# A change to a kernel

A Trainium2 kernel in raw Bass. Each change is traced through the code before it is run; then its result is given, and at the end why.

## The inputs

From the reference program:

~~~python
D_MODEL = 1024
BATCH = 1
SEQ = 256
DEPTH = 1
CONV_WIDTH = 512
CONV_KERNEL = 3
N_HEADS = 8
HEAD_DIM = 64
ATTN_WIDTH = N_HEADS * HEAD_DIM
MOBA_BLOCK = 256
MOBA_TOPK = 3
QUERY_CHUNK = 32
N_GROUPS = 4
EXPERTS_PER_GROUP = 8
N_EXPERTS = N_GROUPS * EXPERTS_PER_GROUP
EXPERT_TOPK = 2
D_EXPERT = 256
LN_EPS = 1e-5
IN_COLS = 3 * CONV_WIDTH + 3 * ATTN_WIDTH + 2 * D_MODEL
SPLITS = [CONV_WIDTH, 2 * CONV_WIDTH, 3 * CONV_WIDTH,
          3 * CONV_WIDTH + ATTN_WIDTH, 3 * CONV_WIDTH + 2 * ATTN_WIDTH,
          3 * CONV_WIDTH + 3 * ATTN_WIDTH, 3 * CONV_WIDTH + 3 * ATTN_WIDTH + D_MODEL]
kernel_name = 'hybrid_conv_moba_hmoe'
_drawn_inputs = setup_inputs
def setup_inputs(seed: int = 0) -> dict:
    key = jax.random.key(seed)
    ks = jax.random.split(key, 16)
    beta = (8.0 * DEPTH) ** -0.25
    nrm = lambda k, shape, sc: jax.random.normal(k, shape, jnp.float32) * sc
    ones = lambda n: jnp.ones((n,), jnp.float32)
    col_scale = jnp.concatenate([
        ones(CONV_WIDTH), ones(CONV_WIDTH), beta * ones(CONV_WIDTH),
        ones(ATTN_WIDTH), ones(ATTN_WIDTH), beta * ones(ATTN_WIDTH), ones(2 * D_MODEL)])
    return {
        'x': nrm(ks[0], (BATCH, SEQ, D_MODEL), 1.0),
        'w_in': nrm(ks[1], (DEPTH, D_MODEL, IN_COLS), D_MODEL ** -0.5) * col_scale,
        'conv_w': nrm(ks[2], (DEPTH, CONV_KERNEL, CONV_WIDTH), CONV_KERNEL ** -0.5),
        'w_out_conv': nrm(ks[3], (DEPTH, CONV_WIDTH, D_MODEL), beta * CONV_WIDTH ** -0.5),
        'w_out_attn': nrm(ks[4], (DEPTH, ATTN_WIDTH, D_MODEL), beta * ATTN_WIDTH ** -0.5),
        'w_o': nrm(ks[5], (DEPTH, D_MODEL, D_MODEL), beta * D_MODEL ** -0.5),
        'ln1_g': 1.0 + nrm(ks[6], (DEPTH, D_MODEL), 0.02),
        'ln1_b': nrm(ks[7], (DEPTH, D_MODEL), 0.02),
        'w_router_group': nrm(ks[8], (DEPTH, D_MODEL, N_GROUPS), D_MODEL ** -0.5),
        'w_router_expert': nrm(ks[9], (DEPTH, D_MODEL, N_EXPERTS), D_MODEL ** -0.5),
        'w_gate': nrm(ks[10], (DEPTH, N_EXPERTS, D_MODEL, D_EXPERT), beta * D_MODEL ** -0.5),
        'w_up': nrm(ks[11], (DEPTH, N_EXPERTS, D_MODEL, D_EXPERT), beta * D_MODEL ** -0.5),
        'w_down': nrm(ks[12], (DEPTH, N_EXPERTS, D_EXPERT, D_MODEL), beta * D_EXPERT ** -0.5),
        'ln2_g': 1.0 + nrm(ks[13], (DEPTH, D_MODEL), 0.02),
        'ln2_b': nrm(ks[14], (DEPTH, D_MODEL), 0.02),
    }
def setup_inputs(seed=0):
    import zlib
    import numpy as np
    out = dict(_drawn_inputs(seed))
    spreads = {}
    factors = {'ln1_b': 2.755, 'ln2_g': 7.51, 'ln2_b': 7.873, 'ln1_g': 2.675}
    for name, (base, spread) in spreads.items():
        noise = np.random.default_rng([zlib.crc32(name.encode()), seed]).standard_normal(out[name].shape)
        drawn = base * np.exp(spread * noise) if base else spread * noise
        out[name] = __import__('jax').numpy.asarray(drawn.astype(out[name].dtype))
    for name, factor in factors.items():
        out[name] = (out[name] * factor).astype(out[name].dtype)
    return out
~~~

## The kernel

This version passes the check below. Parts that the changes do not touch are left out, as marked.

~~~python
import numpy as np
import concourse.bass as bass
from concourse import mybir
from contextlib import ExitStack
F32 = mybir.dt.float32
F32R = mybir.dt.float32r
BF16 = mybir.dt.bfloat16
I32 = mybir.dt.int32
ALU = mybir.AluOpType
ACT = mybir.ActivationFunctionType
AX = mybir.AxisListType
P = 128
SEQ, DM = 256, 1024
TT = SEQ // P
KC = DM // P
CW, AW = 512, 512
CC = CW // P
NH, HD = 8, 64
NG, EPG, DE = 4, 8, 256
NE = NG * EPG
FC = DE // P
QE = 4
NQ = NE // QE
SLOTS = P // QE
NL = NG + NE
EPS = 1e-5
ALPHA = 2.0 ** 0.25
SCALE = HD ** -0.5
MASKED = -1e30
MAX_ROUNDS = NQ + TT * SEQ // SLOTS
N_CONSTS = 11
N_SMALL = 16 * 7
FAR = 1000000
COL_B, COL_C, COL_X, COL_Q, COL_K, COL_V = (CW * i for i in range(6))
COL_GA = 3 * CW + 3 * AW
COL_GB = COL_GA + DM
GRP = 2 * P
NRAW, NSPL = 2, 4
HALF = 512
X1_PARTS = TT
Y_PIECES = ((4, 0, HALF), (5, HALF, HALF + HALF // 2), (6, HALF + HALF // 2, DM))
NY = len(Y_PIECES)
WARM_X, WARM_UNIT, WARM_NORM = 4, 4, 4
WARM_ROUND = 4, 3
WARM_LAST = 2, 4, 6
WARM_ROUTE = 9
KHALF = KC // 2
KPARTS = ((0, 2), (2, KHALF), (KHALF, KC))
XG_BANK = 4, 7, 5
GATE_PARTS = KPARTS
NK = len(KPARTS)
def hybrid_block(nc, x, w_in, conv_w, w_out_conv, w_out_attn, w_o, ln1_g, ln1_b,
                 w_router_group, w_router_expert, w_gate, w_up, w_down, ln2_g, ln2_b, out):
    x_v = x[0, :, :].rearrange("(t p) d -> p t d", p=P)
    out_v = out[0, :, :].rearrange("(t p) d -> p t d", p=P)
    win_v = w_in[0, :, :].rearrange("(p k) c -> p k c", k=KC)
# ... lines 57 to 68 left out
    with ctx:
        def sb(name, shape, dt=F32, where=ctx):
            return where.enter_context(nc.sbuf_tensor(name, shape, dt))
        def sem(name):
            return ctx.enter_context(nc.semaphore(name))
# ... lines 74 to 90 left out
        gcol = sb("gcol", [P, KC])
        bcol = sb("bcol", [P, KC])
# ... lines 93 to 161 left out
        xg = sb("xg", [P, KC, P], where=xg_scope)
        xg_scope.close()
        h_scope = ExitStack()
        hs = sb("hs", [P, DE], where=h_scope)
        sb("h_gap", [P, DM - DE - FC * P], where=h_scope)
        hT = sb("hT", [P, FC, P], where=h_scope)
        h_scope.close()
        ys = sb("ys", [P, DM])
        comb_scope = ExitStack()
        hot = sb("hot", [P, TT, 2, NE], where=comb_scope)
        part = sb("part", [P, TT, NE], where=comb_scope)
        share = sb("share", [P, 2, TT, NG + 1], where=comb_scope)
        comb_scope.close()
        sg_scope = ExitStack()
        sg = sb("sg", [P, DE], where=sg_scope)
        sg_scope.close()
# ... lines 178 to 184 left out
        x1p = sb("x1p", [P, TT, KC, P])
# ... lines 186 to 197 left out
        rt = sb("rt", [P, 4, TT, NL], where=rt_scope)
        top = sb("top", [P, TT, 8], where=rt_scope)
        top_id = sb("top_id", [P, TT, 8], mybir.dt.uint32, rt_scope)
        passed = sb("passed", [P, MAX_ROUNDS + 1, NQ], where=rt_scope)
        chosen = sb("chosen", [P, TT, NE], BF16, rt_scope)
# ... lines 203 to 205 left out
        before = sb("before", [P, P], BF16, route_scope)
        ones_b = sb("ones_b", [P, P], BF16, route_scope)
        zeros_b = sb("zeros_b", [P, P], BF16, route_scope)
        expert_id = sb("expert_id", [P, NE], mybir.dt.uint32, route_scope)
# ... lines 210 to 213 left out
        both = sb("both", [P, NL], where=route_scope)
        route_scope.close()
        rt_scope.close()
        offs_scope.close()
        dn_r = sb("dn_r", [P, FC, DM])
        bank = [ctx.enter_context(nc.psum_tensor(f"bank{i}", [P, HALF], F32)) for i in range(8)]
        gu = [gu0, gu1]
        raw = [raw0, raw1]
        yt = [yt0, yt1]
        dn_early = [dn_z, dn_o, dn_x, dn_r]
        NE_EARLY = len(dn_early)
        result = gu0[:, 0, 0, :, :].rearrange("p k c -> p (k c)").rearrange("p (t d) -> p t d", t=TT)
        spare = gu0[:, 0, 1, :, :].rearrange("p k c -> p (k c)")
# ... lines 227 to 290 left out
        parts_ps = sem("parts_ps")
        lT_done = sem("lT_done")
        logit_ps = sem("logit_ps")
        gexp_in = sem("gexp_in")
        gexp_done = sem("gexp_done")
        routed = sem("routed")
        offs_read = sem("offs_read")
        rank_ps = sem("rank_ps")
        rank_read = sem("rank_read")
        rounds_done = sem("rounds_done")
        quads_done = sem("quads_done")
        y_link = sem("y_link")
        rstd2_done = sem("rstd2_done")
# ... lines 304 to 312 left out
        xg_ps = sem("xg_ps")
        xg_a = sem("xg_a")
        xg_v = sem("xg_v")
# ... lines 316 to 328 left out
        NA = len(phase_a)
        PB = NA + len(lead)
        JP = KC // 2
        START = {"q": COL_Q, "k": COL_K, "v": COL_V, "cc": COL_C, "cx": COL_X, "cb": COL_B,
# ... lines 333 to 336 left out
        UNITS = 2 * len(sequence)
        U0 = 2 * PB
        UPJ = 8
        APART_AT = P // 2
        AHEAD = NSPL - 2
        UA = 12
        LAST_PROBS = UA + 3 * CC
        assert UPJ % NSPL == 0 and UNITS == U0 + UPJ * (JP - 1) + 2
        def unit(n):
            return sequence[n // 2][0], 2 * sequence[n // 2][1] + n % 2
        def evacuated(n):
            mine = ("q", "k", "v", "cc")
            on_act = unit(n)[0] in mine
            return on_act, sum((unit(m)[0] in mine) == on_act for m in range(n + 1))
        block = ctx.enter_context(nc.Block())
        @block.sync
        def _(sp):
            def load_pair(slot, kind, idx, first=False):
                s = raw_in[slot]
                dst = raw[slot][:, :].rearrange("p (k c) -> p k c", k=KC)
# ... lines 357 to 369 left out
            def load_gu(h, q, experts=range(QE), parts=range(2)):
                for c in parts:
                    for e in experts:
                        sp.dma_start(gu[h][:, e, c, :, :],
                                     (wg_v, wu_v)[c][:, bass.ds(q * QE + e, 1), :, :]).then_inc(gu_in[h], 16)
            def load_dn_early(i, rows=slice(0, FC)):
                sp.dma_start(dn_early[i][:, rows, :], wd_v[:, QE + i, rows, :]).then_inc(dn_early_in, 16)
            def load_dn_one(q, e):
                sp.dma_start(dn[:, bass.ds(e, 1), :, :],
                             wd_v[:, bass.ds(q * QE + e, 1), :, :]).then_inc(dn_in[q % 2], 16)
            def load_dn(q):
                for e in range(QE):
                    load_dn_one(q, e)
            def load_dn_cols(i, q):
                _, lo, hi = Y_PIECES[i]
                if i == 0:
                    for j in range(FC):
                        sp.dma_start(dn[:, :, j, lo:hi],
                                     wd_v[:, q * QE:(q + 1) * QE, j, lo:hi]).then_inc(dn_left_in[j], 16)
                    sp.dma_start(dn[:, :, 0, hi:DM],
                                 wd_v[:, q * QE:(q + 1) * QE, 0, hi:DM]).then_inc(dn_first_rows_in, 16)
                else:
                    sp.dma_start(dn[:, :, 1, lo:hi],
                                 wd_v[:, q * QE:(q + 1) * QE, 1, lo:hi]).then_inc(dn_cols_in[i], 16)
            def load_last_gu(c):
                for e in range(QE):
                    for i in range(2 if c and e == QE - 1 else 1):
                        ks = slice(i * KHALF, (i + 1) * KHALF) if c and e == QE - 1 else slice(0, KC)
                        sp.dma_start(gu[(NQ - 1) % 2][:, e, c, ks, :],
                                     (wg_v, wu_v)[c][:, (NQ - 1) * QE + e, ks, :]
                                     ).then_inc(last_up_end if i else last_gu_in[c][e], 16)
            for t in range(TT):
                sp.dma_start(x1[:, t, :], x_v[:, t, :]).then_inc(x_in[t], 16)
# ... lines 403 to 444 left out
            sp.wait_ge(x1p_done, TT)
            load_gu(1, 1, [0], parts=[0])
            def through(q):
                return sp.value_load(bounds[0:1, bass.ds(q, 1)], min_val=1, max_val=MAX_ROUNDS)
            sp.wait_ge(rounds_done, 1)
            over = through(1)
            sp.wait_ge(quads_done, 1)
            load_dn_early(3, slice(1, FC))
            for i, (lo, hi) in enumerate(GATE_PARTS):
                ks = slice(lo, hi)
                sp.wait_ge(gate_ps[i], over)
                sp.dma_start(gu0[:, :, 0, ks, :], wg_v[:, 2 * QE:3 * QE, ks, :]).then_inc(gate2_in, 16)
            sp.wait_ge(gu_ps, over)
            load_gu(0, 2, parts=[1])
            sp.wait_ge(y_ps, NY * over)
            load_dn(2)
            sp.wait_ge(gu_ps, through(2))
            load_gu(1, 3, parts=[0])
            sp.wait_ge(y_ps, NY * through(2))
# ... lines 464 to 487 left out
        def _(pool):
            linked = [0]
            def link(ins):
                linked[0] += 1
                ins.then_inc(pool_link, 1)
                pool.wait_ge(pool_link, linked[0])
            def const(ins):
                ins.then_inc(consts, 1)
            link(pool.memset(ident[:, :], 0.0))
            pool.affine_select(out=ident[:, :], in_=ident[:, :], compare_op=ALU.not_equal, fill=1.0,
# ... lines 498 to 552 left out
        def _(act):
            def high(n, j=None):
                pair, s, more = n // 2, n % NSPL, 0 if j is None else j
                if n % 2 == 0:
                    act.wait_ge(raw_in[pair % NRAW], more * 16 * UPJ // NRAW
                                + 32 * (pair // NRAW + (pair % NRAW > 0)))
                if n >= NSPL:
                    by_pair = n % 2 == 0 and unit(n - NSPL)[0] == "v"
                    act.wait_ge(unit_done, more * UPJ + n - NSPL + 1 + by_pair)
                act.activation(wh[:, s, :].rearrange("p (k c) -> p k c", k=KC),
                               raw[pair % NRAW][:, :].rearrange("p (k c) -> p k c", k=KC)
                               [:, :, n % 2 * P:(n % 2 + 1) * P], ACT.Copy).then_inc(hi_done, 1)
# ... lines 565 to 586 left out
            def x_high(b):
                t, g = b // 2, b % 2
                act.wait_ge(xT_ps, b + 1)
                act.activation(xh[:, g * KHALF:(g + 1) * KHALF, t * P:(t + 1) * P],
                               bank[b][:, :].rearrange("p (k s) -> p k s", k=KHALF),
                               ACT.Copy).then_inc(xh_done, 1)
            def gates(done, halves=range(2)):
                for m in halves:
                    act.wait_ge(unit_done, done + m + 1)
                    act.activation(sig[:, m, :], bank[4 + m][:, :], ACT.Sigmoid).then_inc(sig_done, 1)
            for b in range(2 * TT):
                x_high(b)
            for n in range(2):
                for h in range(2):
                    act.wait_ge(first_in[h], 16)
                    ks = slice(h * KC // 2, (h + 1) * KC // 2)
                    ins = act.activation(wh[:, n, :].rearrange("p (k c) -> p k c", k=KC)[:, ks, :],
                                         raw0[:, :].rearrange("p (k c) -> p k c", k=KC)
                                         [:, ks, n * P:(n + 1) * P], ACT.Copy)
                    ins.then_inc(hi_done if h else first_hi, 1)
            for n in range(U0):
                kind, c = unit(n)
# ... lines 609 to 616 left out
                if kind == "q":
                    act.activation(qT[:, c, :], src, ACT.Copy, scale=SCALE).then_inc(evac_a, 1)
                elif kind == "k":
                    act.activation(kT[:, c, :], src, ACT.Copy).then_inc(evac_a, 1)
# ... lines 621 to 638 left out
            def y_high(j, m):
                act.wait_ge(y_done, 2 * j + m + 1)
                act.wait_ge(unit_done, UPJ * j + U0 + m - 1)
                act.activation(yh[:, m, :], yt[m][:, :], ACT.Copy).then_inc(yh_done, 1)
# ... lines 643 to 662 left out
            act.wait_ge(neg_mean_done, 1)
            for t in range(TT):
                act.wait_ge(z_sb[t], 2)
                act.activation(x1p[:, t, :, :], zx[:, t, :].rearrange("q (p k) -> q k p", k=KC), ACT.Identity,
                               scale=rstd[:, t:t + 1], bias=neg_mean[:, t:t + 1]).then_inc(x1p_done, 1)
            def take_gathered(n):
                for i in range(NK - 1):
                    act.wait_ge(xg_ps, NK * n - (NK - 1) + i)
                    lo = KPARTS[i][0]
                    for k in range(*KPARTS[i]):
                        act.activation(xg[:, k, :], bank[XG_BANK[i]][:, (k - lo) * P:(k - lo + 1) * P], ACT.Identity,
                                       scale=gcol[:, k:k + 1], bias=bcol[:, k:k + 1]).then_inc(xg_a, 1)
            def compute(n):
                act.wait_ge(gate_ps[-1], n)
                act.activation(sg[:, :], bank[6][:, 0:DE], ACT.Sigmoid).then_inc(sg_done, 1)
                act.wait_ge(hT_ps, n)
                act.activation(hT[:, :, :], bank[4][:, 0:SEQ].rearrange("p (j s) -> p j s", j=FC),
                               ACT.Copy).then_inc(hT_done, 1)
                act.wait_ge(put_ps, n)
                act.wait_ge(bank_free[6], n + 1)
                act.activation(put[:, :], bank[7][:, SEQ:2 * SEQ], ACT.Copy).then_inc(put_done, 1)
                for i in (0, 2):
                    b, lo, hi = Y_PIECES[i]
                    act.wait_ge(y_ps, NY * n - (NY - 1) + i)
                    act.activation(ys[:, lo:hi], bank[b][:, 0:hi - lo], ACT.Copy).then_inc(y_taken[i], 1)
            act.wait_ge(gexp_in, 1)
            act.activation(e_out, e_in, ACT.Exp).then_inc(gexp_done, 1)
# ... lines 690 to 697 left out
            for t in range(TT):
                act.wait_ge(rstd2_done, t + 1)
                act.activation(by_rstd[:, t, :], ident[:, :], ACT.Copy, scale=rstd[:, t:t + 1]).then_inc(diag_done, 1)
                if t == 0:
                    act.wait_ge(diag_done, 1)
                    act.activation(by_mean[:, 0, :], by_rstd[:, 0, :], ACT.Copy,
                                   scale=moments[:, 0, 0:1]).then_inc(diag_done, 1)
            for t, b in enumerate((4, 7)):
                act.wait_ge(normed_ps[t], 1)
# ... lines 707 to 710 left out
        def _(dve):
            linked = [0]
            def link(ins):
                linked[0] += 1
                ins.then_inc(dve_link, 1)
                dve.wait_ge(dve_link, linked[0])
            def low(n, j=None):
                pair, s, more = n // 2, n % NSPL, 0 if j is None else j
                dve.wait_ge(hi_done, more * UPJ + n + 1)
                dve.tensor_tensor(wl[:, s, :].rearrange("p (k c) -> p k c", k=KC),
                                  raw[pair % NRAW][:, :].rearrange("p (k c) -> p k c", k=KC)
                                  [:, :, n % 2 * P:(n % 2 + 1) * P],
                                  wh[:, s, :].bitcast(F32).rearrange("p (k c) -> p k c", k=KC),
                                  ALU.subtract).then_inc(lo_done, 1)
            def attention(i):
                c = i // 3
                if i % 3 == 0 and c < CC:
                    for j in range(2):
# ... lines 729 to 731 left out
                        dve.scalar_tensor_tensor(
                            sc[:, j, :, :], dist[:, :, :], float(2.0 ** (-8.0 * (2 * c + j + 1) / NH)),
                            bank[j][:, 0:3 * P].rearrange("p (b k) -> p b k", b=3),
                            ALU.mult, ALU.add).then_inc(score_sb, 1)
                    for j in range(2):
                        dve.wait_ge(score_sb, 2 * c + j + 1)
# ... lines 738 to 753 left out
            def x_low(b):
                t, g = b // 2, b % 2
                ks, cols = slice(g * KHALF, (g + 1) * KHALF), slice(t * P, (t + 1) * P)
                dve.wait_ge(xh_done, b + 1)
                dve.tensor_tensor(xl[:, ks, cols], bank[b][:, :].rearrange("p (k s) -> p k s", k=KHALF),
                                  xh[:, ks, cols].bitcast(F32), ALU.subtract).then_inc(xl_done, 1)
# ... lines 760 to 773 left out
            def scale_router():
                dve.wait_ge(consts, N_CONSTS)
                dve.wait_ge(small_in, N_SMALL)
                dve.tensor_tensor(both[:, :], ident[:, 0:NL], ident[:, APART_AT:APART_AT + NL], ALU.add)
                for v, cols in ((wrg, slice(0, NG)), (wre, slice(NG, NL))):
                    for w, o in ((gcol, 0), (bcol, NL)):
                        ins = dve.tensor_tensor(wr[:, :, o + cols.start:o + cols.stop], v[:, :, :],
                                                w[:, :].unsqueeze(2).to_broadcast([P, KC, cols.stop - cols.start]),
                                                ALU.mult)
                link(ins)
                dve.tensor_reduce(rsum_b[:, :], wr[:, :, :].rearrange("p k c -> p c k"), AX.X,
                                  ALU.add).then_inc(wrb_done, 1)
# ... lines 786 to 818 left out
            def y_chunk(j, m, done):
                dve.wait_ge(unit_done, done + m + 1)
                dve.wait_ge(sig_done, 2 * j + m + 1)
                dve.tensor_tensor(sig[:, m, :], sig[:, m, :], bank[6 + m][:, :],
                                  ALU.mult).then_inc(y_link, 1)
                dve.wait_ge(y_link, 2 * j + m + 1)
                dve.tensor_tensor(yt[m][:, :], sig[:, m, 0:SEQ], sig[:, m, SEQ:2 * SEQ],
                                  ALU.add).then_inc(y_done, 1)
            def y_low(j, m):
                dve.wait_ge(yh_done, 2 * j + m + 1)
                dve.tensor_tensor(yl[:, m, :], yt[m][:, :], yh[:, m, :].bitcast(F32),
                                  ALU.subtract).then_inc(yl_done, 1)
            for m in range(2):
                y_chunk(0, m, U0 - 2)
            def add_x(t, h):
                dve.wait_ge(unit_done, U0 + UPJ)
                dve.scalar_tensor_tensor(bank[2 * t + h][:, :], x1[:, t, h * HALF:(h + 1) * HALF], ALPHA,
                                         bank[2 * t + h][:, :], ALU.mult, ALU.add).then_inc(seeded, 1)
            for j in range(JP - 1):
                for i in range(UPJ):
# ... lines 839 to 847 left out
            def variance(t):
                link(dve.bn_aggr(moments[:, t, :], stats[:, t, :, :]))
                dve.tensor_scalar(moments[:, t, 1:2], moments[:, t, 1:2], EPS, None,
                                  ALU.add).then_inc(moment_done, 1)
            dve.wait_ge(bias_ps, 1)
            dve.tensor_copy(rsum_b[:, :], bank[4][:, 0:2 * NL]).then_inc(bias_read, 1)
# ... lines 854 to 862 left out
            def take_parts(t):
                dve.wait_ge(parts_ps, t + 1)
                dve.tensor_copy(lT[:, t, :], bank[4 + t][:, 0:P]).then_inc(lT_done, 1)
# ... lines 866 to 873 left out
            def over(v, n):
                return v.unsqueeze(2).to_broadcast([P, TT, n])
            def first_max(v, key, n, top, eq, hot, scratch, op=ALU.is_equal):
                link(dve.tensor_reduce(top, v, AX.X, ALU.max))
                for t in range(TT):
                    ins = dve.scalar_tensor_tensor(eq[:, t, :], v[:, t, :], top[:, t:t + 1], key,
                                                   ALU.is_ge, ALU.mult)
                link(ins)
                link(dve.tensor_reduce(scratch, eq, AX.X, ALU.max))
                link(dve.tensor_tensor(hot, eq, over(scratch, n), op))
            logit = rt[:, 0, :, :]
            gl, el = logit[:, :, 0:NG], logit[:, :, NG:NL]
            masked = rt[:, 1, :, 0:NE]
            hot1, hot2, top1, top2 = hot[:, :, 0, :], hot[:, :, 1, :], top[:, :, 0], top[:, :, 1]
            geq, gother = (rt[:, i, :, 0:NG] for i in (2, 3))
            gtop, tmp, gsum, w1, w2 = (rs[:, i, :] for i in range(5))
            dve.wait_ge(logit_ps, 1)
            for t in range(TT):
                ins = dve.scalar_tensor_tensor(logit[:, t, :], bank[4][:, t * NL:(t + 1) * NL],
                                               rstd[:, t:t + 1], offs[:, t, :], ALU.mult, ALU.add
                                               ).then_inc(offs_read, 1)
            dve.wait_ge(offs_read, TT)
            first_max(gl, group_key[:, :], NG, gtop, geq, gother, tmp, ALU.not_equal)
            for t in range(TT):
                ins = dve.scalar_tensor_tensor(masked[:, t, :].rearrange("p (g e) -> p g e", g=NG),
                                               gother[:, t, :].unsqueeze(2).to_broadcast([P, NG, EPG]), MASKED,
                                               el[:, t, :].rearrange("p (g e) -> p g e", g=NG),
                                               ALU.mult, ALU.add)
            link(ins)
            for t in range(TT):
                ins = dve.max(top[:, t, :], masked[:, t, :])
            link(ins)
            for t in range(TT):
                ins = dve.max_index(top_id[:, t, :], top[:, t, :], masked[:, t, :])
            link(ins)
            link(dve.tensor_tensor(hot[:, :, :, :], expert_id[:, :].unsqueeze(1).unsqueeze(1).to_broadcast(
                [P, TT, 2, NE]), top_id[:, :, 0:2].unsqueeze(3).to_broadcast([P, TT, 2, NE]), ALU.is_equal))
            dve.tensor_tensor(chosen[:, :, :], hot1, hot2, ALU.add).then_inc(routed, 1)
            dve.tensor_tensor(e_in[:, :, 0:NG], gl, over(gtop, NG), ALU.subtract)
            dve.tensor_tensor(e_in[:, :, NG], top2, top1, ALU.subtract).then_inc(gexp_in, 1)
            dve.wait_ge(rank_ps, 1)
            ranks = bank[5][:, 0:TT * NE].rearrange("p (t n) -> p t n", t=TT)
            link(dve.scalar_tensor_tensor(rank[:, :, :], ranks, float(FAR), chosen[:, :, :], ALU.add, ALU.mult))
            counts = bank[5][0:1, TT * NE:(TT + 1) * NE].rearrange("p (q e) -> p q e", q=NQ)
            rf, ri = rounds_f[0:1, :, :], rounds_i[0:1, 0, 0:NQ]
            def pick_slots(quad):
                for t in range(TT):
                    dve.tensor_tensor(pick[:, t, :, :],
                                      slot_id[:, :].unsqueeze(1).to_broadcast([P, QE, SLOTS]),
                                      rank[:, t, bass.ds(quad * QE, QE)].unsqueeze(2).to_broadcast(
                                          [P, QE, SLOTS]), ALU.is_equal).then_inc(pick_done, 1)
            pick_slots(0)
            link(dve.tensor_reduce(rf[:, 0, NQ:2 * NQ], counts, AX.X, ALU.max))
            dve.engine_nop().then_inc(rank_read, 1)
            link(dve.tensor_scalar(ri, rf[:, 0, NQ:2 * NQ], float(SLOTS - 1), None, ALU.add))
            link(dve.tensor_scalar(ri, ri, SLOTS.bit_length() - 1, None, ALU.logical_shift_right))
# ... lines 930 to 936 left out
            n_c = MAX_ROUNDS + 1
            link(dve.tensor_tensor(passed[0:1, :, :], round_id[0:1, :].unsqueeze(2).to_broadcast([1, n_c, NQ]),
                                   rf[:, 3, NQ:2 * NQ].unsqueeze(1).to_broadcast([1, n_c, NQ]), ALU.is_ge))
            link(dve.tensor_reduce(quad_f[0:1, :], passed[0:1, :, :], AX.X, ALU.add))
            dve.tensor_scalar(quad_of[0:1, :], quad_f[0:1, :], float(NQ - 1), None, ALU.min).then_inc(quads_done, 1)
            def take_gathered(n):
                dve.wait_ge(xg_ps, NK * n)
                for k in range(KC // 2, KC):
                    dve.tensor_scalar(xg[:, k, :], bank[5][:, k % 4 * P:(k % 4 + 1) * P],
                                      gcol[:, k:k + 1], bcol[:, k:k + 1], ALU.mult, ALU.add).then_inc(xg_v, 1)
            dve.wait_ge(gexp_done, 1)
            link(dve.tensor_reduce(gsum, e_out[:, :, 0:NG], AX.X, ALU.add))
            link(dve.scalar_tensor_tensor(w1, e_out[:, :, NG], 1.0, gsum, ALU.add, ALU.mult))
            link(dve.reciprocal(w1, w1))
            link(dve.tensor_tensor(w2, w1, e_out[:, :, NG], ALU.mult))
            dve.tensor_tensor(comb[:, :, :], hot1, over(w1, NE), ALU.mult)
            link(dve.tensor_tensor(part[:, :, :], hot2, over(w2, NE), ALU.mult))
            link(dve.tensor_tensor(comb[:, :, :], comb[:, :, :], part[:, :, :], ALU.add))
            def weigh_slots(n, quad):
                dve.wait_ge(pick_done, 2 * n)
                for t in range(TT):
                    dve.tensor_tensor(pick[:, t, :, :], pick[:, t, :, :],
                                      comb[:, t, bass.ds(quad * QE, QE)].unsqueeze(2).to_broadcast(
                                          [P, QE, SLOTS]), ALU.mult).then_inc(pickw_done, 1)
                dve.tensor_scalar(rank[:, :, bass.ds(quad * QE, QE)], rank[:, :, bass.ds(quad * QE, QE)],
                                  float(-SLOTS), None, ALU.add).then_inc(round_link, 1)
            def compute(c, coming):
                dve.wait_ge(sg_done, c + 1)
                dve.tensor_tensor(sg[:, :], sg[:, :], bank[6][:, 0:DE],
                                  ALU.mult).then_inc(round_link, 1)
                dve.wait_ge(round_link, 2 * c + 2)
                dve.wait_ge(gu_ps, c + 1)
                dve.tensor_tensor(hs[:, :], sg[:, :], bank[5][:, 0:DE],
                                  ALU.mult).then_inc(bank_free[6], 1)
                dve.wait_ge(put_ps, c + 1)
                pick_slots(coming)
            def take_y(c):
                b, lo, hi = Y_PIECES[1]
                dve.wait_ge(y_ps, NY * c + 2)
                dve.tensor_copy(ys[:, lo:hi], bank[b][:, 0:hi - lo]).then_inc(y_taken[1], 1)
            take_gathered(1)
            weigh_slots(1, 0)
            dve.wait_ge(rounds_done, 1)
            dve.wait_ge(quads_done, 1)
            last = dve.value_load(bounds[0:1, NQ + 1:NQ + 2], min_val=NQ - 1, max_val=MAX_ROUNDS)
            with dve.Fori(0, last) as c:
# ... lines 983 to 990 left out
            dve.tensor_scalar(less_scaled, lng[:, 0:HALF], -1.0, None, ALU.mult)
            dve.wait_ge(added, first + 1)
            dve.bn_stats(stats[:, 0, 0, :], bank[0][:, :])
            take_y(last)
            dve.wait_ge(added, first + TT)
            dve.bn_stats(stats[:, 1, 0, :], bank[2][:, :])
            dve.tensor_tensor(scaled, bank[0][:, :], lng[:, 0:HALF], ALU.mult).then_inc(scaled_done, 1)
            for t in range(TT):
                dve.wait_ge(added, first + TT + (NY - 1) * (t + 1))
                link(dve.bn_stats(stats[:, t, 1, :], bank[2 * t + 1][:, :]))
                variance(t)
            def centre(dst, t, h):
                cols = slice(h * HALF, (h + 1) * HALF)
                return dve.scalar_tensor_tensor(dst, bank[2 * t + h][:, :], moments[:, t, 0:1], lng[:, cols],
                                                ALU.subtract, ALU.mult)
            def finish(t, h):
                cols = slice(h * HALF, (h + 1) * HALF)
                dve.scalar_tensor_tensor(result[:, t, cols], result[:, t, cols], rstd[:, t:t + 1], lnb[:, cols],
                                         ALU.mult, ALU.add).then_inc(result_done[t][h], 1)
            dve.wait_ge(moment_done, 2 * TT)
            link(centre(result[:, 0, HALF:DM], 0, 1))
# ... lines 1012 to 1017 left out
        def _(pe):
            def low_words(n):
                s = n % NSPL
                return (wh[:, s, :].rearrange("p (k c) -> p k c", k=KC),
                        wl[:, s, :].rearrange("p (k c) -> p k c", k=KC))
            def product(dst, n, ks, high_in, low_in):
                h, l = low_words(n)
                for i, k in enumerate(ks):
                    for w, v in ((h, high_in), (h, low_in), (l, high_in)):
                        mm = pe.matmul(dst, w[:, k, :], v[:, i, :], start=(i == 0 and w is h and v is high_in),
                                       stop=(i == len(ks) - 1 and w is l))
                return mm
# ... lines 1030 to 1046 left out
            def late_low_product(dst, n):
                h, l = low_words(n)
                pe.wait_ge(hi_done, n + 1)
                for k in range(KC):
                    for v in (xh, xl):
                        pe.matmul(dst, h[:, k, :], v[:, k, :], start=(k == 0 and v is xh), stop=False)
                pe.wait_ge(lo_done, n + 1)
                for k in range(KC):
                    mm = pe.matmul(dst, l[:, k, :], xh[:, k, :], start=False, stop=(k == KC - 1))
                return mm
            def zero_sums():
                for b in range(2 * TT):
                    mm = pe.matmul(bank[b][:, :], zeros_b[:, :],
                                   zeros_b[:, :].unsqueeze(1).to_broadcast([P, HALF // P, P]),
                                   start=True, stop=True, skip_group_check=True)
                return mm
            def add_residual():
                for t in range(TT):
                    for h in range(2):
                        pe.matmul(bank[2 * t + h][:, :], ident[:, :], x1n[:, t, h * HALF:(h + 1) * HALF],
                                  start=False, stop=True, skip_group_check=True).then_inc(added, 1)
            def branches(n, j, m):
                pe.wait_ge(lo_done, UPJ * j + n + 1)
                if m == 0:
                    pe.wait_ge(ol_done, CC)
                    pe.wait_ge(zl_done, CC)
                product(bank[6 + m][:, 0:SEQ], n, range(CC), zh, zl)
                product(bank[6 + m][:, SEQ:2 * SEQ], n, range(CC, KC), oh, ol).then_inc(unit_done, 1)
# ... lines 1075 to 1110 left out
            def stay_warm(n, b=7):
                for _ in range(n):
                    pe.matmul(bank[b][:, 0:P], ident[:, :], ident[:, :], start=True, stop=True)
# ... lines 1114 to 1197 left out
            def transpose_tile(t):
                pe.wait_ge(z_sb[t], 2)
                for k in range(KC):
                    mm = pe.transpose(bank[4 + 2 * t + k // 4][:, (k % 4) * P:(k % 4 + 1) * P],
                                      zx[:, t, k::KC], ident[:, :])
                    if k % 4 == 3:
                        mm.then_inc(x1T_ps, 1)
            def logit_parts(t):
                for k in range(KC):
                    if t and k % KHALF == 0:
                        pe.wait_ge(bank_free[6 + k // KHALF], 1)
                    at = APART_AT * (k % 2)
                    mm = pe.matmul(bank[4 + t][at:at + NL, 0:P], wr[:, k, 0:NL], x1T[:, k, t * P:(t + 1) * P],
                                   start=(k < 2), stop=(k >= KC - 2), skip_group_check=True)
                mm.then_inc(parts_ps, 1)
            def logits(t):
                pe.wait_ge(lT_done, t + 1)
                return pe.matmul(bank[4][:, t * NL:(t + 1) * NL], lT[:, t, :], both[:, :],
                                 start=True, stop=True, skip_group_check=True)
# ... lines 1217 to 1223 left out
            logits(0)
            logits(1).then_inc(logit_ps, 1)
            pe.wait_ge(moment_done, TT)
            zero_sums()
            stay_warm(WARM_ROUTE)
            pe.wait_ge(routed, 1)
            first, second = chosen[:, 0, :], chosen[:, 1, :]
            pe.matmul(bank[5][:, 0:NE], before[:, :], first, start=True, stop=True)
            pe.matmul(bank[5][:, NE:2 * NE], ones_b[:, :], first, start=True, stop=False)
            pe.matmul(bank[5][:, NE:2 * NE], before[:, :], second, start=False, stop=True)
            pe.matmul(bank[5][:, TT * NE:(TT + 1) * NE], ones_b[:, :], first, start=True, stop=False)
            pe.matmul(bank[5][:, TT * NE:(TT + 1) * NE], ones_b[:, :], second,
                      start=False, stop=True).then_inc(rank_ps, 1)
            def gather(c, parts):
                for i in parts:
                    lo, hi = KPARTS[i]
                    for k in range(lo, hi):
                        for t in range(TT):
                            if k == 0:
                                pe.wait_ge(pick_done, 2 * c + t + 1)
                            mm = pe.matmul(bank[XG_BANK[i]][:, (k - lo) * P:(k - lo + 1) * P], x1p[:, t, k, :],
                                           pick[:, t, :, :].rearrange("p e s -> p (e s)"),
                                           start=(t == 0), stop=(t == TT - 1))
                    mm.then_inc(xg_ps, 1)
            pe.wait_ge(x1p_done, TT)
            def dn_loaded(q):
                if q == 1:
                    pe.wait_ge(dn_early_in, 16 * (NE_EARLY + 1))
                else:
                    pe.wait_ge(dn_in[q % 2], 16 * QE * ((q - q % 2) // 2 + 1 - q % 2))
            def dn_of(q, e):
                if (q, e) == (3, 0):
                    return dn_r
                return dn_early[e] if q == 1 else dn[:, e, :, :]
            def quad(q, first, half, loads, last_quad):
                    w = gu[half]
                    end = pe.alloc_register(f"end{q}")
                    with pe.Fori(first, end) as c:
                        gather(c, range(NK - 1 if q == 0 else NK))
                        pe.wait_ge(bank_free[6], c + 1)
                        if not last_quad:
                            pe.wait_ge(gu_in[half], 16 * QE * (2 * loads - (half == 0 and loads > 1)))
                        if q == 2:
                            pe.wait_ge(gate2_in, 16 * len(GATE_PARTS))
                        for part in range(2):
                            if last_quad:
                                for e in range(QE):
                                    pe.wait_ge(last_gu_in[part][e], 16)
                                    if part and e < QE - 1:
                                        stay_warm(WARM_LAST[e])
                            for k in range(KC):
                                if last_quad and part == 1 and k == KHALF:
                                    pe.wait_ge(last_up_end, 16)
                                if q == 0 and part == 0 and k == KHALF:
                                    pe.wait_ge(rank_read, 1)
                                    gather(c, [NK - 1])
                                if part == 0 and k < KC // 2:
                                    pe.wait_ge(xg_a, KC // 2 * c + k + 1)
                                elif part == 0:
                                    pe.wait_ge(xg_v, KC // 2 * c + k - KC // 2 + 1)
                                for e in range(QE):
                                    g = slice(SLOTS * e, SLOTS * (e + 1))
# ... lines 1286 to 1308 left out
                        pe.wait_ge(hT_done, c + 1)
                        def down(i, rows=range(FC)):
                            b, lo, hi = Y_PIECES[i]
                            if last_quad and i == 0:
                                pe.wait_ge(dn_left_in[rows[0]], 16)
                            elif last_quad:
                                pe.wait_ge(dn_cols_in[i] if FC - 1 in rows else dn_first_rows_in, 16)
                            elif i == 0:
                                dn_loaded(q)
# ... lines 1318 to 1322 left out
                            if FC - 1 in rows:
                                mm.then_inc(y_ps, 1)
                        def scatter(i, tiles=range(TT)):
                            _, lo, hi = Y_PIECES[i]
                            pe.wait_ge(y_taken[i], c + 1)
                            if i == 0:
                                pe.wait_ge(put_done, c + 1)
                            for t in tiles:
                                pe.matmul(bank[2 * t + lo // HALF][:, lo % HALF:lo % HALF + hi - lo],
                                          put[:, t * P:(t + 1) * P], ys[:, lo:hi], start=False, stop=True,
                                          skip_group_check=True).then_inc(added, 1)
# ... lines 1334 to 1369 left out
_INS = ['x', 'w_in', 'conv_w', 'w_out_conv', 'w_out_attn', 'w_o', 'ln1_g', 'ln1_b',
        'w_router_group', 'w_router_expert', 'w_gate', 'w_up', 'w_down', 'ln2_g', 'ln2_b']
def kernel(**inputs):
# ... lines 1373 to 1378 left out
    for name in _INS:
        a = _np.ascontiguousarray(inputs[name])
        arrays[f"in_{name}"] = a
        args.append(nc.dram_tensor(f"in_{name}", a.shape, _mybir.dt.from_np(a.dtype),
                                   kind="ExternalInput").ap())
    args.append(nc.dram_tensor("out_0", (1, SEQ, DM), _mybir.dt.float32, kind="ExternalOutput").ap())
# ... lines 1385 to 1388 left out
~~~

## The check

Each version is built for the chip and then run in the instruction-level simulator with its race detector on. The run must end, and the outputs must be finite and agree with the reference within bounds. A version can fail by a data race, a semaphore race, a deadlock, NaN or inf, wrong values, a read of memory that it has not written, or a refusal by the build. The simulator fills memory that was never written with NaN and refuses most reads of bytes that still belong to an earlier tile.

## Change 1, to the kernel above

~~~diff
--- before.py
+++ after.py
@@ -45,9 +45,9 @@
 WARM_LAST = 2, 4, 6
 WARM_ROUTE = 9
 KHALF = KC // 2
-KPARTS = ((0, 2), (2, KHALF), (KHALF, KC))
-XG_BANK = 4, 7, 5
-GATE_PARTS = KPARTS
+KPARTS = ((0, 1), (1, 2), (2, KHALF), (KHALF, 6), (6, KC))
+XG_BANK = 4, 7, 5, 4, 7
+GATE_PARTS = ((0, 2), (2, KHALF), (KHALF, KC))
 NK = len(KPARTS)
 def hybrid_block(nc, x, w_in, conv_w, w_out_conv, w_out_attn, w_o, ln1_g, ln1_b,
                  w_router_group, w_router_expert, w_gate, w_up, w_down, ln2_g, ln2_b, out):
@@ -168,7 +168,7 @@
         h_scope.close()
         ys = sb("ys", [P, DM])
         comb_scope = ExitStack()
-        hot = sb("hot", [P, TT, 2, NE], where=comb_scope)
+        hot = sb("hot", [P, TT, 2, NE], BF16, comb_scope)
         part = sb("part", [P, TT, NE], where=comb_scope)
         share = sb("share", [P, 2, TT, NG + 1], where=comb_scope)
         comb_scope.close()
@@ -294,6 +294,7 @@
         gexp_in = sem("gexp_in")
         gexp_done = sem("gexp_done")
         routed = sem("routed")
+        chosen_done = sem("chosen_done")
         offs_read = sem("offs_read")
         rank_ps = sem("rank_ps")
         rank_read = sem("rank_read")
@@ -448,12 +449,13 @@
                 return sp.value_load(bounds[0:1, bass.ds(q, 1)], min_val=1, max_val=MAX_ROUNDS)
             sp.wait_ge(rounds_done, 1)
             over = through(1)
-            sp.wait_ge(quads_done, 1)
-            load_dn_early(3, slice(1, FC))
             for i, (lo, hi) in enumerate(GATE_PARTS):
                 ks = slice(lo, hi)
                 sp.wait_ge(gate_ps[i], over)
                 sp.dma_start(gu0[:, :, 0, ks, :], wg_v[:, 2 * QE:3 * QE, ks, :]).then_inc(gate2_in, 16)
+                if i == 0:
+                    sp.wait_ge(quads_done, 1)
+                    load_dn_early(3, slice(1, FC))
             sp.wait_ge(gu_ps, over)
             load_gu(0, 2, parts=[1])
             sp.wait_ge(y_ps, NY * over)
@@ -666,7 +668,7 @@
                 act.activation(x1p[:, t, :, :], zx[:, t, :].rearrange("q (p k) -> q k p", k=KC), ACT.Identity,
                                scale=rstd[:, t:t + 1], bias=neg_mean[:, t:t + 1]).then_inc(x1p_done, 1)
             def take_gathered(n):
-                for i in range(NK - 1):
+                for i in range(3):
                     act.wait_ge(xg_ps, NK * n - (NK - 1) + i)
                     lo = KPARTS[i][0]
                     for k in range(*KPARTS[i]):
@@ -885,7 +887,7 @@
             gl, el = logit[:, :, 0:NG], logit[:, :, NG:NL]
             masked = rt[:, 1, :, 0:NE]
             hot1, hot2, top1, top2 = hot[:, :, 0, :], hot[:, :, 1, :], top[:, :, 0], top[:, :, 1]
-            geq, gother = (rt[:, i, :, 0:NG] for i in (2, 3))
+            geq, gother = (rt[:, i, 0, 0:TT * NG].rearrange("p (t g) -> p t g", g=NG) for i in (2, 3))
             gtop, tmp, gsum, w1, w2 = (rs[:, i, :] for i in range(5))
             dve.wait_ge(logit_ps, 1)
             for t in range(TT):
@@ -894,23 +896,23 @@
                                                ).then_inc(offs_read, 1)
             dve.wait_ge(offs_read, TT)
             first_max(gl, group_key[:, :], NG, gtop, geq, gother, tmp, ALU.not_equal)
-            for t in range(TT):
-                ins = dve.scalar_tensor_tensor(masked[:, t, :].rearrange("p (g e) -> p g e", g=NG),
-                                               gother[:, t, :].unsqueeze(2).to_broadcast([P, NG, EPG]), MASKED,
-                                               el[:, t, :].rearrange("p (g e) -> p g e", g=NG),
-                                               ALU.mult, ALU.add)
-            link(ins)
+            link(dve.scalar_tensor_tensor(masked.rearrange("p t (g e) -> p t g e", g=NG),
+                                          gother.unsqueeze(3).to_broadcast([P, TT, NG, EPG]), MASKED,
+                                          el.rearrange("p t (g e) -> p t g e", g=NG), ALU.mult, ALU.add))
             for t in range(TT):
                 ins = dve.max(top[:, t, :], masked[:, t, :])
             link(ins)
             for t in range(TT):
                 ins = dve.max_index(top_id[:, t, :], top[:, t, :], masked[:, t, :])
             link(ins)
-            link(dve.tensor_tensor(hot[:, :, :, :], expert_id[:, :].unsqueeze(1).unsqueeze(1).to_broadcast(
-                [P, TT, 2, NE]), top_id[:, :, 0:2].unsqueeze(3).to_broadcast([P, TT, 2, NE]), ALU.is_equal))
-            dve.tensor_tensor(chosen[:, :, :], hot1, hot2, ALU.add).then_inc(routed, 1)
+            dve.tensor_tensor(hot[:, :, :, :], expert_id[:, :].unsqueeze(1).unsqueeze(1).to_broadcast(
+                [P, TT, 2, NE]), top_id[:, :, 0:2].unsqueeze(3).to_broadcast([P, TT, 2, NE]),
+                ALU.is_equal).then_inc(routed, 1)
+            dve.wait_ge(routed, 1)
+            dve.tensor_tensor(chosen[:, :, :], hot1, hot2, ALU.add).then_inc(chosen_done, 1)
             dve.tensor_tensor(e_in[:, :, 0:NG], gl, over(gtop, NG), ALU.subtract)
             dve.tensor_tensor(e_in[:, :, NG], top2, top1, ALU.subtract).then_inc(gexp_in, 1)
+            dve.wait_ge(chosen_done, 1)
             dve.wait_ge(rank_ps, 1)
             ranks = bank[5][:, 0:TT * NE].rearrange("p (t n) -> p t n", t=TT)
             link(dve.scalar_tensor_tensor(rank[:, :, :], ranks, float(FAR), chosen[:, :, :], ALU.add, ALU.mult))
@@ -940,10 +942,12 @@
             link(dve.tensor_reduce(quad_f[0:1, :], passed[0:1, :, :], AX.X, ALU.add))
             dve.tensor_scalar(quad_of[0:1, :], quad_f[0:1, :], float(NQ - 1), None, ALU.min).then_inc(quads_done, 1)
             def take_gathered(n):
-                dve.wait_ge(xg_ps, NK * n)
-                for k in range(KC // 2, KC):
-                    dve.tensor_scalar(xg[:, k, :], bank[5][:, k % 4 * P:(k % 4 + 1) * P],
-                                      gcol[:, k:k + 1], bcol[:, k:k + 1], ALU.mult, ALU.add).then_inc(xg_v, 1)
+                for i in range(3, NK):
+                    dve.wait_ge(xg_ps, NK * n - (NK - 1) + i)
+                    lo = KPARTS[i][0]
+                    for k in range(*KPARTS[i]):
+                        dve.tensor_scalar(xg[:, k, :], bank[XG_BANK[i]][:, (k - lo) * P:(k - lo + 1) * P],
+                                          gcol[:, k:k + 1], bcol[:, k:k + 1], ALU.mult, ALU.add).then_inc(xg_v, 1)
             dve.wait_ge(gexp_done, 1)
             link(dve.tensor_reduce(gsum, e_out[:, :, 0:NG], AX.X, ALU.add))
             link(dve.scalar_tensor_tensor(w1, e_out[:, :, NG], 1.0, gsum, ALU.add, ALU.mult))
@@ -1227,16 +1231,17 @@
             zero_sums()
             stay_warm(WARM_ROUTE)
             pe.wait_ge(routed, 1)
-            first, second = chosen[:, 0, :], chosen[:, 1, :]
-            pe.matmul(bank[5][:, 0:NE], before[:, :], first, start=True, stop=True)
-            pe.matmul(bank[5][:, NE:2 * NE], ones_b[:, :], first, start=True, stop=False)
-            pe.matmul(bank[5][:, NE:2 * NE], before[:, :], second, start=False, stop=True)
-            pe.matmul(bank[5][:, TT * NE:(TT + 1) * NE], ones_b[:, :], first, start=True, stop=False)
-            pe.matmul(bank[5][:, TT * NE:(TT + 1) * NE], ones_b[:, :], second,
-                      start=False, stop=True).then_inc(rank_ps, 1)
+            for n, tiles in enumerate(([(before, 0)], [(ones_b, 0), (before, 1)], [(ones_b, 0), (ones_b, 1)])):
+                for w, t in tiles:
+                    for i in range(2):
+                        mm = pe.matmul(bank[5][:, n * NE:(n + 1) * NE], w[:, :], hot[:, t, i, :],
+                                       start=((w, t) == tiles[0] and i == 0), stop=((w, t) == tiles[-1] and i == 1))
+            mm.then_inc(rank_ps, 1)
             def gather(c, parts):
                 for i in parts:
                     lo, hi = KPARTS[i]
+                    if i >= 3:
+                        pe.wait_ge(xg_a, KHALF * c + i - 2)
                     for k in range(lo, hi):
                         for t in range(TT):
                             if k == 0:
@@ -1259,7 +1264,7 @@
                     w = gu[half]
                     end = pe.alloc_register(f"end{q}")
                     with pe.Fori(first, end) as c:
-                        gather(c, range(NK - 1 if q == 0 else NK))
+                        gather(c, range(2 if q == 0 else NK))
                         pe.wait_ge(bank_free[6], c + 1)
                         if not last_quad:
                             pe.wait_ge(gu_in[half], 16 * QE * (2 * loads - (half == 0 and loads > 1)))
@@ -1274,9 +1279,11 @@
                             for k in range(KC):
                                 if last_quad and part == 1 and k == KHALF:
                                     pe.wait_ge(last_up_end, 16)
+                                if q == 0 and part == 0 and k == 2:
+                                    pe.wait_ge(rank_read, 1)
+                                    gather(c, [2, 3])
                                 if q == 0 and part == 0 and k == KHALF:
-                                    pe.wait_ge(rank_read, 1)
-                                    gather(c, [NK - 1])
+                                    gather(c, [4])
                                 if part == 0 and k < KC // 2:
                                     pe.wait_ge(xg_a, KC // 2 * c + k + 1)
                                 elif part == 0:
~~~

### Trace

**Step 1. The diff, hunk by hunk.**
- Constants: `KPARTS` grows from three parts to five, `XG_BANK` is 4, 7, 5, 4, 7, and `GATE_PARTS` keeps its three old ranges. `NK` becomes 5.
- `hot` becomes BF16, so `part` and `share` move down.
- A new semaphore, `chosen_done`.
- SP: the `dn_r` row 1 load, with its `quads_done` wait, moves behind the first gate reload.
- ACT `take_gathered`: three parts, k = 0..3, from banks 4, 7, 5.
- DVE: `geq`/`gother` are compact views of `rt`; the `masked` update is one instruction; `routed` follows `hot`; `chosen` gets its own semaphore.
- DVE `take_gathered`: parts 3 and 4 from banks 4 and 7.
- PE: ranks from `hot`, six accumulation pairs reduced to three groups; `gather` waits on `xg_a` for parts 3 and 4; in quad 0, parts 2 and 3 are gathered at k = 2 and part 4 at k = 4.

**Step 2. Bank reuse within a round.** Does part 3 overwrite bank 4 before ACT has read part 0? PE waits `xg_a >= KHALF * c + i - 2`. ACT raises `xg_a` once per k for k = 0..3, so 4 a round. For c = 0, part 3 waits for 1 (the k = 0 read of bank 4) and part 4 waits for 2 (the k = 1 read of bank 7). For c = 5 the values are 21 and 22, against 20 from earlier rounds. Each increment sits on the reading activation, so it fires on completion. Widths are 256 columns in banks 4 and 7 and 256 in bank 5, all inside 512. No collision arises.

**Step 3. Counts of `xg_ps`.** PE adds 5 a round, in order 0..4 in every quad: quad 0 calls `range(2)`, `[2, 3]`, `[4]`. ACT for n = 1 waits 1, 2, 3; DVE waits 4, 5. For n = 6: 26, 27, 28, then 29, 30. `xg_v` still rises by 4 a round, so PE's waits 4c+1..4c+4 for k = 4..7 hold. DVE writes k = 4, 5 from bank 4 and 6, 7 from bank 7, with `k - lo` giving columns 0 and 128. Values match the gathered places.

**Step 4. Can the new PE wait close a cycle?** In quads 1 to 3, PE stands inside `gather` at part 3 until ACT finishes k = 0. ACT needs only `xg_ps >= 5c+1`, already issued by PE, and the end of its own `compute` of the previous round. That needs `put_ps`, `y_ps` and `bank_free[6]`, from work PE issued earlier and from DVE's previous round. In quad 0, k = 2 waits `rank_read`, which DVE raises after `rank_ps` and `pick_slots(0)`, neither depending on these gathers. ACT reaches round 1 after `gexp_in`, raised before DVE waits `rank_ps`. There is no cycle.

**Step 5. Bank 5 in round 0.** Part 2 now goes to bank 5, where the ranks lie. `rank_read` is raised by an `engine_nop` after linked reads of `ranks` and `counts`, and the wait on it moved ahead of `gather(c, [2, 3])`. The initial `range(2)` touches only banks 4 and 7. In later rounds bank 5 is guarded by `scatter`'s `y_taken[1]` wait, bank 4 by `y_taken[0]`, and bank 7's `put` half by `put_done`. The placement of the last scatters is left out.

**Step 6. Later writers of banks 4 and 7.** DVE now reads these banks, so who writes them next? The gate's k = 7 waits `xg_v >= 4c+4`, the last DVE read. Printed `stay_warm(WARM_LAST[e])` runs only in `part` 1, after that. The `put` products need the weighted `pick`; `weigh_slots` follows `take_gathered` on DVE, which the Trainium skill's TensorE page calls strict FIFO. The exact lines for `put`, `hT` and `WARM_ROUND` are left out, but that dependency orders `put`.

**Step 7. `pick` and `xg` reuse.** `weigh_slots` overwrites `pick` in place. DVE's last gather wait is `5n - 4 + 4 = 5n`, so every gather product has finished. `xg` shares bytes with `hs`, `hT` and `ys`. DVE's earlier write at `5n - 1` still follows previous-round PE reads, because matmuls complete in program order, as the TensorE page states.

**Step 8. `hot` as BF16.** Its values are 0 and 1, exact. Size: 2·2·32·2 = 256 bytes, then `part` 256 and `share` 80, total 592 against 848. `sg` covers 1024 bytes at the same base, so the moved tensors stay beneath it. ACT writes `sg` after `gate_ps[-1]`, whose products wait on `xg_v`, which follows DVE's last use of `hot`, `part` and `e_out`; PE's rank reads are earlier in its own stream. Tenants in the omitted allocation lines cannot be checked.

**Step 9. Rank products.** For n = 0, `(before, 0)` is both first and last: i = 0 starts, i = 1 stops. For n = 1, start is at `(ones_b, 0)`, i = 0, and stop at `(before, 1)`, i = 1. For n = 2, the tile numbers distinguish the ends. Groups run in sequence, so no start clears an open group. before·(hot1 + hot2) equals before·chosen. The operands are bf16 on both sides. The comparison of distinct handles should be false, which gives the right flags.

**Step 10. DVE ordering.** `hot` raises `routed`; DVE waits it before the `chosen` add. `chosen_done` is waited before `rank`. `e_in` reads linked values. `hot` is read for `comb` much later, after the same wait. PE and DVE both wait `routed >= 1`, from a single increment.

**Step 11. Compact `gother`.** `rt[:, 3, 0, 0:8]` fits in 36 columns; t = 1 is at 4..7. `first_max` writes `eq[:, t, :]` there and reduces to `[P, TT]`. The 4-D broadcast has strides 4, 1, 0 over 2, 4, 8; the output and `el` have 36, 8, 1. All three have the shape `[P, 2, 4, 8]`. The first two free dimensions of `gother` fold into one, and the last two of the others fold. The neighbouring `hot` instruction uses three free dimensions too. A refusal is not indicated.

**Step 12. SP order.** Row 1 of `dn_r` now waits `gate_ps[0] >= over`. Is `over` reachable without that row? `load_dn(2)` waits `NY * over`, which frees quad 0's `dn`, so `over` ends quad 0. PE needs `dn_early_in >= 80` only in quad 1. `quads_done` is still waited first. The load is later, not circular.

**Step 13. `gate_ps` length.** Its creation and increments are left out. The printed users index it through `GATE_PARTS`, unchanged in content; nothing printed ties it to `NK`.

**Step 14. Forecast.** The riskiest new access is part 3 and 4 reusing banks 4 and 7 in the same round; `pe.wait_ge(xg_a, KHALF * c + i - 2)` closes it, with `xg_v` closing the read side. No fault follows from printed lines, so the expectation is that the check passes, with residual risk in the omitted lines.

Verdict before the run: it passes the check (chance of passing: 80 in 100).

### Result

The version passed the check. It also gave the right result on a Trainium2 chip.

## Why change 1 passed

A near version failed with a data race:

~~~text
PsumBankConflict: PSUM bank conflict (core 0): Activation READ(bank4) and the earlier PE WRITE(bank4) both use PSUM bank 4, partitions 0-31, and nothing orders them: the earlier instruction is PE instruction #1390 and engine Activation is only synchronized with PE instructions through #1388.
Prior Instruction I-3043 :  PE Matmult out=[dt.float32@bank4_set+128:[[512, 128], [1, 128]]] in=[dt.float32@pick_set+128:[[256, 128], [1, 128]], dt.float32@x1p_set+1152:[[2048, 128], [1, 128]]] start_tensor_calc=False stop_tensor_calc=True tile_size=(128, 128) tile_position=(0, 0)  update:S[xg_ps]++1
[cut]
~~~

From that version to this one (the hunks that bear on the fault; 2 others are left out):

~~~diff
--- before.py
+++ after.py
@@ -46,5 +46,6 @@
 WARM_ROUTE = 9
 KHALF = KC // 2
-KPARTS = ((0, 1), (1, 2), (2, 3), (3, 4), (4, 5), (5, KC))
+KPARTS = ((0, 1), (1, 2), (2, KHALF), (KHALF, 6), (6, KC))
+XG_BANK = 4, 7, 5, 4, 7
 GATE_PARTS = ((0, 2), (2, KHALF), (KHALF, KC))
 NK = len(KPARTS)
@@ -217,7 +218,4 @@
         dn_r = sb("dn_r", [P, FC, DM])
         bank = [ctx.enter_context(nc.psum_tensor(f"bank{i}", [P, HALF], F32)) for i in range(8)]
-        def gathered_at(k):
-            b, at = (4, k) if k < 2 else (7, k - 2) if k < KHALF else (5, k - KHALF)
-            return bank[b][:, at * P:(at + 1) * P]
         gu = [gu0, gu1]
         raw = [raw0, raw1]
@@ -671,8 +669,10 @@
                                scale=rstd[:, t:t + 1], bias=neg_mean[:, t:t + 1]).then_inc(x1p_done, 1)
             def take_gathered(n):
-                for k in range(KHALF):
-                    act.wait_ge(xg_ps, NK * n - (NK - 1) + k)
-                    act.activation(xg[:, k, :], gathered_at(k), ACT.Identity,
-                                   scale=gcol[:, k:k + 1], bias=bcol[:, k:k + 1]).then_inc(xg_a, 1)
+                for i in range(3):
+                    act.wait_ge(xg_ps, NK * n - (NK - 1) + i)
+                    lo = KPARTS[i][0]
+                    for k in range(*KPARTS[i]):
+                        act.activation(xg[:, k, :], bank[XG_BANK[i]][:, (k - lo) * P:(k - lo + 1) * P], ACT.Identity,
+                                       scale=gcol[:, k:k + 1], bias=bcol[:, k:k + 1]).then_inc(xg_a, 1)
             def compute(n):
                 act.wait_ge(gate_ps[-1], n)
@@ -1240,9 +1241,11 @@
                 for i in parts:
                     lo, hi = KPARTS[i]
+                    if i >= 3:
+                        pe.wait_ge(xg_a, KHALF * c + i - 2)
                     for k in range(lo, hi):
                         for t in range(TT):
                             if k == 0:
                                 pe.wait_ge(pick_done, 2 * c + t + 1)
-                            mm = pe.matmul(gathered_at(k), x1p[:, t, k, :],
+                            mm = pe.matmul(bank[XG_BANK[i]][:, (k - lo) * P:(k - lo + 1) * P], x1p[:, t, k, :],
                                            pick[:, t, :, :].rearrange("p e s -> p (e s)"),
                                            start=(t == 0), stop=(t == TT - 1))
~~~

The riskiest place is the gathered tile's use of PSUM banks 4 and 7. ACT now starts on k = 0 as soon as k = 0 alone is gathered, while PE is still gathering. The PSUM page gives the rule: two engines may not access the same bank and quadrant at once, even in disjoint columns.

In the near version, `KPARTS` signalled k = 0 and k = 1 separately, but `gathered_at` put both in bank 4. ACT's wait covered PE only through #1388. PE #1390 was writing `bank4_set+128` from `x1p_set+1152`, which is t = 1, k = 1. The message does not number ACT's read; it is likely the k = 0 activation.

In this version consecutive parts change bank: `XG_BANK = 4, 7, 5, 4, 7`. Parts 0 and 1 hold one k each. Part 2 puts k = 2 and 3 in bank 5 under a single increment, so ACT reads only after both are written.

Banks 4 and 7 return in parts 3 and 4, and `pe.wait_ge(xg_a, KHALF * c + i - 2)` guards that. It needs 4c+1, raised by ACT's k = 0 read of bank 4, then 4c+2, raised by its k = 1 read of bank 7. Removing this wait alone is not run.

The trace in hindsight. The forecast was right. Step 2 settled the return to banks 4 and 7: its waits of 1 and 2 at c = 0, and 21 and 22 at c = 5, recount correctly. No step compared the banks of consecutive parts, which is where the near version failed. One item in step 1 is false: "six accumulation pairs reduced to three groups". The earlier code had five matmuls in three groups; the new loops issue ten, still in three groups. Step 4 names only quads 1 to 3, but `NQ` is 32 // 4 = 8, and every quad other than 0 gathers all five parts at once. Step 11 places `eq` in `rt[:, 3, 0, 0:8]`; `eq` is `geq`, at index 2, and index 3 holds `gother`, which `first_max` writes last. Step 13 says that the printed users index `gate_ps` through `GATE_PARTS`, but ACT's `compute` uses `gate_ps[-1]`.

Step 6 on the `put` products, step 8 on other tenants and step 13 on `gate_ps` rested partly on left-out lines; step 9's handle comparison ("should be false") and step 11's "A refusal is not indicated" were guesses. The simulator pass settles that the build accepts the 4-D operands and that the outputs, which depend on the ranks, agree within bounds. The separate chip result shows a right output there too.

To carry over. When a PSUM hand-over is split into smaller signalled parts, check by bank rather than by column that the producer's next part lies elsewhere, and that each return to a bank waits for an increment that covers the reader's last read there: its own, or a later one that follows from it.
